# A change to a kernel

A Trainium2 kernel in raw Bass. Each change is traced through the code before it is run; then its result is given, and at the end why.

## The inputs

From the reference program:

~~~python
D_MODEL = 1024
BATCH = 1
SEQ = 512
DEPTH = 2
N_MIXERS = 2
CONV_CH = D_MODEL
CONV_KERNEL = 31
GMLP_CHUNK = 128
GMLP_GROUPS = 8
GMLP_DFF = 2 * D_MODEL
GMLP_HALF = GMLP_DFF // 2
GMLP_GROUP_CH = GMLP_HALF // GMLP_GROUPS
FFN_HIDDEN = 2816
FFN_CONV = 3
DEEPNORM_ALPHA = (2.0 * DEPTH) ** 0.25
DEEPNORM_BETA = (8.0 * DEPTH) ** -0.25
LN_EPS = 1e-5
N_CONV_LAYERS = (DEPTH + 1) // 2
N_GMLP_LAYERS = DEPTH // 2
kernel_name = "hybrid_conformer_gmlp_deepnorm"
_drawn_inputs = setup_inputs
def setup_inputs(seed: int = 0) -> dict:
    key = jax.random.key(seed)
    ks = iter(jax.random.split(key, 32))
    def nrm(shape, std):
        return jax.random.normal(next(ks), shape, jnp.float32) * std
    def xavier_out(shape):
        fan_in, fan_out = shape[-2], shape[-1]
        return nrm(shape, DEEPNORM_BETA * (2.0 / (fan_in + fan_out)) ** 0.5)
    na, nb, d = N_CONV_LAYERS, N_GMLP_LAYERS, D_MODEL
    inp = {}
    inp["x"] = nrm((BATCH, SEQ, d), 1.0)
    inp["conv_w_in"] = nrm((na, d, 2 * CONV_CH), d ** -0.5)
    inp["conv_b_in"] = nrm((na, 2 * CONV_CH), 0.02)
    inp["conv_w_dw"] = nrm((na, CONV_KERNEL, CONV_CH), CONV_KERNEL ** -0.5)
    inp["conv_b_dw"] = nrm((na, CONV_CH), 0.02)
    inp["conv_ln_g"] = 1.0 + nrm((na, CONV_CH), 0.05)
    inp["conv_ln_b"] = nrm((na, CONV_CH), 0.02)
    inp["conv_w_out"] = xavier_out((na, CONV_CH, d))
    inp["conv_b_out"] = nrm((na, d), 0.02)
    inp["gmlp_w_in"] = nrm((nb, d, GMLP_DFF), d ** -0.5)
    inp["gmlp_b_in"] = nrm((nb, GMLP_DFF), 0.02)
    inp["gmlp_ln_g"] = 1.0 + nrm((nb, GMLP_HALF), 0.05)
    inp["gmlp_ln_b"] = nrm((nb, GMLP_HALF), 0.02)
    inp["gmlp_w_s"] = nrm((nb, GMLP_GROUPS, GMLP_CHUNK, GMLP_CHUNK), 0.5 * GMLP_CHUNK ** -0.5)
    inp["gmlp_b_s"] = 1.0 + nrm((nb, GMLP_GROUPS, GMLP_CHUNK), 0.1)
    inp["gmlp_w_out"] = xavier_out((nb, GMLP_HALF, d))
    inp["gmlp_b_out"] = nrm((nb, d), 0.02)
    inp["ffn_w_up"] = nrm((DEPTH, d, 2 * FFN_HIDDEN), d ** -0.5)
    inp["ffn_b_up"] = nrm((DEPTH, 2 * FFN_HIDDEN), 0.02)
    inp["ffn_w_dw"] = nrm((DEPTH, FFN_CONV, 2 * FFN_HIDDEN), FFN_CONV ** -0.5)
    inp["ffn_b_dw"] = nrm((DEPTH, 2 * FFN_HIDDEN), 0.02)
    inp["ffn_w_down"] = xavier_out((DEPTH, FFN_HIDDEN, d))
    inp["ffn_b_down"] = nrm((DEPTH, d), 0.02)
    inp["norm1_g"] = 1.0 + nrm((DEPTH, d), 0.05)
    inp["norm1_b"] = nrm((DEPTH, d), 0.02)
    inp["norm2_g"] = 1.0 + nrm((DEPTH, d), 0.05)
    inp["norm2_b"] = nrm((DEPTH, d), 0.02)
    return inp
def setup_inputs(seed=0):
    import zlib
    import numpy as np
    out = dict(_drawn_inputs(seed))
    spreads = {}
    factors = {'conv_b_in': 8.0,
     'conv_b_dw': 6.127,
     'conv_ln_g': 4.127,
     'conv_ln_b': 8.0,
     'conv_b_out': 4.019,
     'gmlp_b_in': 8.0,
     'gmlp_ln_g': 8.0,
     'gmlp_ln_b': 42.643,
     'gmlp_b_out': 4.05,
     'ffn_b_up': 5.427,
     'ffn_b_dw': 5.555,
     'ffn_b_down': 2.798,
     'gmlp_b_s': 2.877}
    for name, (base, spread) in spreads.items():
        noise = np.random.default_rng([zlib.crc32(name.encode()), seed]).standard_normal(out[name].shape)
        drawn = base * np.exp(spread * noise) if base else spread * noise
        out[name] = __import__('jax').numpy.asarray(drawn.astype(out[name].dtype))
    for name, factor in factors.items():
        out[name] = (out[name] * factor).astype(out[name].dtype)
    return out
~~~

## The kernel

This version passes the check below. Parts that the changes do not touch are left out, as marked.

~~~python
import concourse.bass as bass
from concourse import mybir
P = 128
D = 1024
SEQ = 512
DEPTH = 2
NT = SEQ // P
KD = D // P
HID = 2816
KH = HID // P
KQ = KH // 2
HALF = 512
# ... lines 13 to 19 left out
UNIT = 1024
# ... lines 21 to 23 left out
U_CONV_OUT = U_CONV_IN + 2 * KD
# ... lines 25 to 38 left out
LEAD = 3
FIRST = 2
SLICE = 2
# ... lines 42 to 63 left out
BY_DMA = range(LEAD + 2, U_CONV_OUT + 2)
LO_DMAS = [[LEAD + 2], [LEAD + 3], [LEAD + 4]] + [[u, u + 1] for u in range(LEAD + 5, U_CONV_OUT, 2)] + [[U_CONV_OUT], [U_CONV_OUT + 1]]
LO_DMA = {u: d for d in LO_DMAS for u in d}
HCOLS = SEQ // 2
HALVES = [slice(0, HCOLS), slice(HCOLS, SEQ)]
HT = NT // 2
ROOT_AT = 8
# ... lines 71 to 77 stand in the diff
CHUNKS = (slice(0, S_TO // 2), slice(S_TO // 2, S_TO))
AHEAD = 4
SUMS_FROM, SUMS_OVER = 6, 34
SUM_DMAS = [6 * len(range(j, KQ, AHEAD)) + (KQ % 2 if j == (KQ - 1) % AHEAD else 0) for j in range(AHEAD)]
# ... lines 82 to 98 left out
def build_trunk(nc, x_tm_d, x_fm_d, weights_d, params_d, rows_d, spatial_d, out_d):
# ... lines 100 to 129 left out
    xh = place("xh", [P, KD, SEQ], f32r)
    xl = place("xl", [P, KD, SEQ], f32r)
# ... lines 132 to 149 left out
    made = place("made", [P, 8, KQ, HQ], f32, h0)
# ... lines 151 to 153 left out
    a11, a21, a12, a22 = [slot_of(made, i) for i in (2, 4, 5, 7)]
    a11h, a11l, a12h, a12l = [slot_of(parts, i) for i in (1, 0, 6, 3)]
    n5, n5h, n5l = slot_of(made, 4), slot_of(parts, 1), slot_of(parts, 4)
    s2, s2h, s2l = slot_of(made, 2), slot_of(parts, 6), slot_of(parts, 3)
    s4, s4h, s4l = slot_of(made, 5), slot_of(parts, 0), slot_of(parts, 5)
    v7, v7h, v7l = slot_of(made, 2), slot_of(parts, 1), slot_of(parts, 2)
    a22h, a22l = slot_of(parts, 6), slot_of(parts, 7)
    sum4h, sum4l, v2h, v2l = [parts[:, i, S_ROWS, :].rearrange("p k n -> p (k n)") for i in T_SLOTS]
# ... lines 162 to 168 stand in the diff
    p165 = [place(f"p165_{t}", [P, HALF], f32, h0 + o) for t, o in enumerate((33792, 35840))]
    at[0] = h0 + 8 * quarter
    assert at[0] <= nc.sbuf_usable_end, (at[0], nc.sbuf_usable_end)
    hend = at[0]
# ... lines 173 to 197 left out
    bh = place("bh", [P, UNIT], f32r, h0 + T_SLOTS[0] * slot_size + row2)
    bl = place("bl", [P, UNIT], f32r, h0 + T_SLOTS[1] * slot_size + row2)
    scaled_up = place("scaled_up", [P, D], f32, h0 + T_SLOTS[2] * slot_size + row2)
    squares_up = place("squares_up", [P, D], f32, h0 + T_SLOTS[3] * slot_size + row2)
# ... lines 202 to 215 left out
    ps = nc.alloc_psum_tensor("ps", [P, 8, 512], f32)
    sem = nc.alloc_semaphore
# ... lines 218 to 235 left out
    x_hi = sem("x_hi")
    x_lo = sem("x_lo")
# ... lines 238 to 278 left out
    t_sum = sem("t_sum")
    t_hi = sem("t_hi")
    t_lo = sem("t_lo")
    s_sum = sem("s_sum")
    s_hi = sem("s_hi")
    s_lo = sem("s_lo")
# ... lines 285 to 292 stand in the diff
    h_lo = sem("h_lo")
    w_copied = [sem(f"w_copied{i}") for i in range(KQ)]
    w_sum = [sem(f"w_sum{j}") for j in range(AHEAD)]
    a_sum = sem("a_sum")
    s4_sum = sem("s4_sum")
# ... lines 298 to 325 left out
    XC = X0 + 2 * KD
    XN = [XC + 2 * NT * (n + 1) for n in range(3)]
# ... lines 328 to 336 left out
    B0 = [0, 0, 4, 4]
    B1 = [4, 4, 0, 0]
    def split_at(u):
# ... lines 340 to 345 left out
        if u >= LATE:
            k = slice(2 * (u - LATE), 2 * (u - LATE) + 2)
            return xh[:, k, :].rearrange("p k n -> p (k n)"), xl[:, k, :].rearrange("p k n -> p (k n)")
# ... lines 349 to 378 left out
    def strassen_pair(u):
        for layer in range(DEPTH):
            i, c = divmod(u - U_UP[layer], 4)
            if S_FROM <= i < S_TO and c >= 2:
                return layer * NS + i - S_FROM, c
# ... lines 384 to 386 left out
    def quarter_of(x, k, t):
        return x[:, 4 * k:4 * k + 4, t * HQ:(t + 1) * HQ]
    def group(g):
        return slice(g * GROUP, min((g + 1) * GROUP, KQ))
    def products_at(n):
        return B0[n], B0[n] + 2, B1[n], B1[n] + 2, B0[n], B0[n] + 2, B1[n] + 2
# ... lines 393 to 403 left out
        for layer in range(DEPTH):
# ... lines 405 to 414 left out
    def _(eng):
# ... lines 416 to 423 left out
        for k in range(KD):
            if k % SLICE == 0:
                cols = slice(k * P, (k + SLICE) * P)
# ... lines 427 to 462 left out
    def _(eng):
# ... lines 464 to 477 left out
        eng.affine_select(out=ident[:, :], in_=ident[:, :], compare_op=ALU.not_equal, fill=1.0, base=0,
                          pattern=[[-1, P]], channel_multiplier=1).then_inc(const_ok, 1)
# ... lines 480 to 509 left out
        eng.affine_select(out=diagf[1][:, 0:n, :], in_=w, compare_op=ALU.is_equal, fill=0.0,
                          base=0, pattern=[[0, n], [-1, P]], channel_multiplier=1).then_inc(diag_p, 1)
# ... lines 512 to 542 left out
        first, second = slice(0, HALF), slice(HALF, UNIT)
# ... lines 544 to 583 left out
        def up_sums(layer):
            eng.wait_ge(x_lo, XN[2 * layer])
# ... lines 586 to 592 left out
        eng.affine_select(out=wsraw[:, :, :], in_=wsraw[:, :, :], compare_op=ALU.is_ge, fill=0.0,
                          base=0, pattern=[[0, GROUPS], [1, P]], channel_multiplier=-1).then_inc(ws_m, 1)
# ... lines 595 to 604 left out
        eng.tensor_scalar(veps[:, t:t + 1], sqs[:, t:t + 1], 1.0 / D, eps_gap, ALU.mult, ALU.subtract).then_inc(eps_ok, 1)
        root(k, t, 1)
    @block.scalar
    def _(eng):
        def his(units):
            for u in units:
                if u < UNITS:
                    wait_split(eng, u)
                    eng.wait_ge(raw_in[u % RAW], loads_of(u % RAW) + u // RAW * 16)
                    eng.activation(split_at(u)[0], raw[:, u % RAW, :], ACT.Copy).then_inc(w_hi, 1)
                    if u in BY_DMA:
                        eng.activation(split_at(u)[1], raw[:, u % RAW, :], ACT.Copy, scale=-1.0).then_inc(w_neg, 1)
# ... lines 617 to 625 left out
        for k in range(KD):
# ... lines 627 to 632 left out
            eng.activation(xh[:, k, :], xraw[:, k, :], ACT.Copy).then_inc(x_hi, 1)
# ... lines 634 to 636 left out
        def diagonals(j, taps):
            for q in taps:
                c = j * TAPS + PE_FROM[j] + q
                w = par[:, C_CDW_W + c:C_CDW_W + c + 1]
                if j < KD - 1:
                    if j > 2 and q < PE_TAPS[j - 2]:
                        eng.wait_ge(dw_pe, j - 2)
                    last = eng.activation(diagf[j % 2][:, q, :], ident[:, :], ACT.Copy, scale=w)
                else:
                    eng.wait_ge(dw_ok, 2)
                    eng.activation(diagh[:, q, :], ident[:, :], ACT.Copy, scale=w)
                    last = eng.activation(diagl[:, q, :], ident[:, :], ACT.Copy, scale=dwl[:, c:c + 1])
                diag_left[j] -= 1
                if diag_left[j] == 0:
                    last.then_inc(diag, 1)
        def begun(j, k, bank):
# ... lines 653 to 655 left out
            eng.activation(ps[:, bank, :], glu[:, j % 2, k:k + SEQ], ACT.Copy, scale=par[:, c:c + 1]).then_inc(own_ok, 1)
        def products(j, first, last):
            for i in range(first, last):
# ... lines 659 to 669 left out
                eng.activation(dst, glu[:, j % 2, k:k + SEQ], ACT.Copy, scale=par[:, c:c + 1]).then_inc(gp_prod, 1)
        def last_products(h, first, last):
            j = KD - 1
            for i in range(first, last):
# ... lines 674 to 687 left out
                eng.activation(dst, glu[:, j % 2, k:k + HCOLS], ACT.Copy, scale=par[:, c:c + 1]).then_inc(gp_prod, 1)
        def ct_out(j):
            eng.wait_ge(ct_pe, j + 1)
            eng.activation(ctm[:, :, j * P:(j + 1) * P],
                           ps[:, CT, :].rearrange("p (t n) -> p t n", t=NT), ACT.Copy).then_inc(ct_ok, 1)
        def last_ct_out(h):
            eng.wait_ge(ct_stat, h + 1)
            eng.activation(ctm[:, h * HT:(h + 1) * HT, D - P:D],
                           ps[:, CT, HALVES[h]].rearrange("p (t n) -> p t n", t=HT), ACT.Copy).then_inc(ct_ok, 1)
# ... lines 697 to 710 left out
        his([LEAD + 1, LEAD + 2])
        products(0, 4, 5)
        his([LEAD + 3])
# ... lines 714 to 716 left out
        his([LEAD + 4])
        for j in range(1, CHAINED):
# ... lines 719 to 724 left out
            if j == 2:
                eng.wait_ge(bo1_in, 16)
                eng.activation(brow[:, :], brow[:, :], ACT.Copy, scale=1.0 / ALPHA).then_inc(bo1_ok, 1)
# ... lines 728 to 733 left out
            his([2 * j + LEAD + 3])
            products(j, GP_TAPS[j] - 1, GP_TAPS[j])
            if j + 1 < CHAINED:
                his([2 * j + LEAD + 4])
# ... lines 738 to 752 left out
        eng.activation(gluh[:, 1, PAD:CW], glu[:, 1, PAD:CW], ACT.Copy).then_inc(glu_hi, 1)
# ... lines 754 to 757 left out
        his([U_CONV_OUT + 1])
        ct_out(KD - 2)
        last_products(1, 4, LAST_GP[1])
        his([U_CONV_OUT + 2])
        last_ct_out(0)
        ahead = {3: U_CONV_OUT + 3, 11: U_CONV_OUT + 4, 13: U_CONV_OUT + 5, 15: U_CONV_OUT + 6}
        for i in range(2 * KD):
            h, k = divmod(i, KD)
            eng.wait_ge(zt, i + 1)
            if i >= 2:
                eng.wait_ge(x_lo, X0 + i - 1)
# ... lines 769 to 771 left out
            eng.activation(xh[:, k, HALVES[h]], slb[:, i % 2, HALVES[h]], ACT.Copy).then_inc(x_hi, 1)
            if i == 6:
                last_ct_out(1)
            if i in ahead:
                his([ahead[i]])
        his(range(U_CONV_OUT + 7, U_UP0 + 2))
        eng.wait_ge(res0_ok, 16 * NT)
        row(brow[:, :], R_BO2, bo_in)
        def squared(n, t):
            eng.wait_ge(mean_ok, n * NT + t + 1)
            eng.activation(squares_at[n][:, :], res[:, t, :], ACT.Square, bias=negm[:, t:t + 1],
                           accum_out=sqs[:, t:t + 1]).then_inc(sq_ok, 1)
        def block_hi(n, t, q):
# ... lines 785 to 790 stand in the diff
                    block_hi(n, t - 1, 0)
                squared(n, t)
                if n < 3:
                    if t > 0:
# ... lines 795 to 800 stand in the diff
        def ffn_up(layer, u0, bank0):
            first_tap = PAD_TAPS * (layer + 1) + 2 * LATER * KH * layer
            slot0 = IN_RING.index(u0 + RING) % RING
            if layer == 0:
                eng.wait_ge(tapb_ok, 2)
            other = 4 - bank0
            x_bank, y_bank = ps[:, bank0 + 3, 0:HQ], ps[:, bank0 + 2, 0:HQ]
            z_second = ps[:, other + 1, 0:HQ]
            two, three = [(slot0 + c) % RING for c in (2, 3)]
            raw2, raw3 = [(u0 + c) % RAW for c in (2, 3)]
            m0 = layer * NS - S_FROM
            pads = ((gpad, g_in), (vpad, v_in))
            in_banks = (ps[:, other + 2, :], ps[:, other + 3, :])
            in_sbuf = (gacc[:, :], vacc[:, :])
            def ahead(i, c):
                slot, part = (slot0 + c + LEAD) % RING, (u0 + c + LEAD) % RAW
                eng.wait_ge(w_used, i * 4 + (u0 + c + LEAD - RING + 1))
                eng.wait_ge(raw_in[part], i * 16 + loads_of(part) + 16 * ((u0 + c + LEAD) // RAW))
                eng.activation(wh[:, slot, :], raw[:, part, :], ACT.Copy).then_inc(w_hi, 1)
# ... lines 820 to 839 left out
            def high(i, q):
                eng.wait_ge(pr, i * 2 + (q + layer * KH + 1))
                h, f = ((a11h, a11), (a12h, a12))[q]
                eng.activation(h[:, bass.ds(i, 1), :], f[:, bass.ds(i, 1), :], ACT.Copy).then_inc(h_hi, 1)
            def regular(i, split, accs, last=False):
                for q in range(2):
                    split(2 * q)
                    started(i, q, 0, accs)
                    split(2 * q + 1)
                    started(i, q, 1, accs)
                    gate(i, q, accs)
                if last:
                    for q in range(2):
                        high(i, q)
            def kept(v, t, bank):
                eng.activation(held[v][t], bank, ACT.Copy).then_inc(snap, 1)
            def second(i):
                eng.wait_ge(raw_in[raw3], i * 16 + loads_of(raw3) + 16 * ((u0 + 3) // RAW))
                eng.activation(v2h, raw[:, raw3, HALF:UNIT], ACT.Copy).then_inc(w_hi, 1)
            def token_parts(js):
                for j in js:
                    eng.wait_ge(t_sum, T_SUMS * layer + T_ENDS[j])
                    eng.activation(t_h[j], t_f[j], ACT.Copy).then_inc(t_hi, 1)
            def strassen(i, more, between=None):
                eng.wait_ge(w_used, i * 4 + u0)
                eng.wait_ge(s_sum, i * 4 + (4 * m0 + 2))
                eng.activation(wh[:, three, :], raw[:, raw3, :], ACT.Copy).then_inc(s_hi, 1)
                eng.wait_ge(s_sum, i * 4 + (4 * m0 + 3))
                eng.activation(sum2h[:, :], raw[:, raw2, 0:HALF], ACT.Copy).then_inc(s_hi, 1)
                eng.wait_ge(s_sum, i * 4 + (4 * m0 + 4))
                eng.activation(sum4h, raw[:, raw2, HALF:UNIT], ACT.Copy).then_inc(s_hi, 1)
                started(i, 0, 0, in_banks)
                if between:
                    between()
                ahead(i, 1)
                started(i, 0, 1, in_banks)
                eng.wait_ge(st_pe, i * 5 + (5 * m0 + 1))
                kept(0, 0, x_bank)
                gate(i, 0, in_banks)
                ahead(i, 2)
# ... lines 880 to 883 left out
                ahead(i, 3)
# ... lines 885 to 888 left out
                products_read(i, 1)
                for v, (buf, signal) in enumerate(pads):
                    eng.wait_ge(st_rd, i * 4 + (4 * m0 + 2 * v + 2))
                    eng.activation(in_banks[v], buf[:, FPAD:], ACT.Identity, scale=par[:, bass.ds(newest_at(i, 1, v), 1)],
# ... lines 893 to 905 stand in the diff
                    eng.wait_ge(pr, 2 * S_TO + layer * KH)
                if c in (1, 3):
# ... lines 908 to 914 stand in the diff
                strassen(i, True)
            strassen(S_TO - 1, False)
            regular(KQ - 1, highs, in_sbuf, True)
        def ffn_down(layer, n, u0, rows):
            def hi_of(to, of, g):
                eng.activation(to[:, group(g), :], of[:, group(g), :], ACT.Copy).then_inc(a_hi, 1)
            for i in range(3 * KQ):
                his([u0 + LEAD + i])
                if i == ROWS_AT:
                    rows()
                if i == KQ:
                    eng.wait_ge(c_rd, READS * layer + R_P1 + 2)
                    eng.activation(p16[:, :, :], ps[:, B0[n]:B0[n] + 2, :], ACT.Copy).then_inc(u_ok, 1)
# ... lines 928 to 945 left out
            if n == 3:
                eng.wait_ge(norm_in, 32 * 4)
                eng.wait_ge(q_ok, 4 * DEPTH)
                eng.activation(ps[:, GROW_BANK:GROW_BANK + 2, :], grow[:, :].rearrange("p (b n) -> p b n", b=2),
                               ACT.Copy).then_inc(grow_ok, 1)
            his([u0 + 3 * KQ + 3])
            if n == 3:
                his([u0 + 3 * KQ + 4, u0 + 3 * KQ + 5])
            squared(n, 0)
            if n < 3:
                his([u0 + 3 * KQ + 4])
            eng.wait_ge(sq_ok, n * NT + 1)
            squared(n, 1)
            if n < 3:
                his([u0 + 3 * KQ + 5])
                his([U_GV, U_GV + 1])
                block_hi(n, 0, 0)
                block_hi(n, 0, 1)
                his([U_GV + 2, U_GV + 3])
# ... lines 965 to 999 left out
        for h in range(2):
            for t in range(NT):
                eng.wait_ge(v_ev, h * NT + t + 1)
                eng.activation(vtm[:, t, h * HALF:(h + 1) * HALF], vtm[:, t, h * HALF:(h + 1) * HALF], ACT.Gelu).then_inc(v_gelu, 1)
                if h == 0:
                    his([U_GV + 4 + t])
            if h == 0:
                row(glb[:, :], R_GLB, gm_in)
                his(range(U_GU, U_GU + LEAD))
        his([U_GU + LEAD])
        eng.wait_ge(ws_m, 1)
        eng.activation(wsp[:, :, 0, :], wsraw[:, :, :], ACT.Copy).then_inc(ws_hi, 1)
# ... lines 1012 to 1014 left out
        for j in range(KD - 1):
            gelu_u(j)
            his([U_GU + 4 + j])
            if j < NT:
                eng.wait_ge(v_n, j + 1)
                eng.activation(vh[:, j, :], vtm[:, j, :], ACT.Copy).then_inc(v_hi, 1)
        eng.wait_ge(res_ok, NT)
        row(brow[:, :], R_BO4, bo_in)
        for g in range(GROUPS):
# ... lines 1024 to 1026 left out
            eng.activation(xh[:, g, :], uu[:, g, :], ACT.Copy).then_inc(us_hi, 1)
            if g == 0:
                gelu_u(KD - 1)
            if g == 1:
                his([U_GOUT + 3])
            if g % 2 and g >= 3:
                his([U_GOUT + 4 + (g - 3) // 2])
# ... lines 1034 to 1038 left out
    def _(eng):
        def los(units):
            for u in units:
                if u < UNITS:
                    wait_split(eng, u)
                    eng.wait_ge(w_hi, u + 1)
                    h, l = split_at(u)
                    eng.tensor_tensor(l, raw[:, u % RAW, :], h.bitcast(f32), ALU.subtract).then_inc(w_lo, 1)
# ... lines 1047 to 1054 left out
        for k in range(KD):
# ... lines 1056 to 1064 left out
            eng.tensor_tensor(xl[:, k, :], xraw[:, k, :], xh[:, k, :].bitcast(f32), ALU.subtract).then_inc(x_lo, 1)
# ... lines 1066 to 1068 left out
        eng.tensor_tensor(dwl[:, :], par[:, C_CDW_W:C_CDW_W + KD * TAPS], dwh[:, :].bitcast(f32), ALU.subtract).then_inc(dw_ok, 1)
# ... lines 1070 to 1075 left out
        def gated_low(j):
            eng.wait_ge(glu_hi, j + 2 - KD)
            eng.tensor_tensor(glul[:, j % 2, PAD:CW], glu[:, j % 2, PAD:CW], gluh[:, j % 2, PAD:CW].bitcast(f32),
                              ALU.subtract).then_inc(glu_lo, 1)
# ... lines 1080 to 1134 left out
        for bank in SIXTH:
# ... lines 1136 to 1141 left out
        eng.scalar_tensor_tensor(out=cbuf[:, j % 2, :], in0=gsum[:, j % 2, :], scalar=par[:, c:c + 1],
                                 in1=ps[:, CHAIN[j % 2], :], op0=ALU.add, op1=ALU.add).then_inc(conv_c, 1)
# ... lines 1144 to 1164 left out
        def normalized(h, part):
            for t in range(h * HT, (h + 1) * HT):
                c = ctm[:, t, ZC_PARTS[part] * P:ZC_PARTS[part + 1] * P]
                eng.tensor_scalar(c, c, mv[:, t, 0:1], rstd[:, t:t + 1], ALU.subtract, ALU.mult).then_inc(zc, 1)
        def own_taps(h):
# ... lines 1170 to 1183 left out
            half = gsum[:, j % 2, HALVES[h]]
            for part in own:
                n = stat(eng.tensor_tensor(half, part, half, ALU.add))
# ... lines 1187 to 1200 left out
        ahead = {2: U_CONV_OUT + 2, 4: U_CONV_OUT + 3, 11: U_CONV_OUT + 4, 13: U_CONV_OUT + 5, 15: U_CONV_OUT + 6}
        for i in range(2 * KD):
            h, k = divmod(i, KD)
            eng.wait_ge(x_hi, X0 + i + 1)
            eng.tensor_tensor(xl[:, k, HALVES[h]], slb[:, i % 2, HALVES[h]], xh[:, k, HALVES[h]].bitcast(f32),
                              ALU.subtract).then_inc(x_lo, 1)
# ... lines 1207 to 1222 left out
            if i in ahead:
                los([ahead[i]])
        los(range(U_CONV_OUT + 7, U_UP0 + 2))
        def half_sum(n, t, h):
            r = res[:, t, h * HALF:(h + 1) * HALF]
            bank = (B1 if h else B0)[n] + t
# ... lines 1229 to 1239 left out
        def second_half(n, t, u_end):
# ... lines 1241 to 1255 left out
            last = n == 3 and t == NT - 1
            for c in ((slice(0, HALF), slice(HALF, D)) if last else (slice(0, D),)):
                eng.scalar_tensor_tensor(out=res[:, t, c], in0=scaled_at[n][:, c], scalar=rstd[:, t:t + 1], in1=brow_n[:, c],
                                         op0=ALU.mult, op1=ALU.add).then_inc(x_ok, 1)
        def block_lo(n, t):
            for q in range(2):
                eng.wait_ge(x_hi, XC + n * 2 * NT + 2 * t + q + 1)
                eng.tensor_tensor(xl[:, 4 * q:4 * q + 4, t * P:(t + 1) * P],
                                  ps[:, B0[n] + 2 * (t % 2) + q, :].rearrange("p (k n) -> p k n", k=4),
                                  xh[:, 4 * q:4 * q + 4, t * P:(t + 1) * P].bitcast(f32), ALU.subtract).then_inc(x_lo, 1)
        def norm(n, u_end):
            for t in range(NT):
                second_half(n, t, u_end)
                if n < 3 and t in (0, 2):
                    los([EARLY[n] + 2 + t // 2])
# ... lines 1271 to 1277 left out
        def low_row(layer, q):
            eng.wait_ge(h_hi, KH * layer + KH - 1 + q)
            h, l, f = ((a11h, a11l, a11), (a12h, a12l, a12))[q]
            row = slice(KQ - 1, KQ)
            eng.tensor_tensor(l[:, row, :], f[:, row, :], h[:, row, :].bitcast(f32), ALU.subtract).then_inc(h_lo, 1)
        def low_rows(layer, k):
            rows = CHUNKS[k]
            eng.wait_ge(h_hi, layer * KH + S_TO * (k + 1))
            for l, f, h in ((a11l, a11, a11h), (a12l, a12, a12h)):
                eng.tensor_tensor(l[:, rows, :], f[:, rows, :], h[:, rows, :].bitcast(f32), ALU.subtract).then_inc(h_lo, S_TO // 2)
        def second_difference(layer, first, last, done):
            eng.wait_ge(a_sum, 2 * KQ * layer + done)
            rows = slice(first, last)
            eng.tensor_tensor(s2[:, rows, :], n5[:, rows, :], a11[:, rows, :], ALU.subtract).then_inc(a_sum, last - first)
        def ffn_up(layer, u0, bank0):
            slot0 = IN_RING.index(u0 + RING) % RING
            first_tap = PAD_TAPS * (layer + 1) + 2 * LATER * KH * layer
            eng.wait_ge(x_ok, (2 * layer + 1) * NT)
            eng.memset(gpad[:, 0:FPAD], 0.0).then_inc(tap, PAD_TAPS // 2)
# ... lines 1297 to 1302 stand in the diff
            raw2, raw3 = [(u0 + c) % RAW for c in (2, 3)]
            m0 = layer * NS - S_FROM
            pads = ((gpad, g_in), (vpad, v_in))
            in_banks = (ps[:, other + 2, :], ps[:, other + 3, :])
            in_sbuf = (gacc[:, :], vacc[:, :])
            def ahead(i, c):
                slot, part = (slot0 + c + LEAD) % RING, (u0 + c + LEAD) % RAW
                eng.wait_ge(w_hi, i * 4 + (u0 + c + LEAD + 1))
                eng.tensor_tensor(wl[:, slot, :], raw[:, part, :], wh[:, slot, :].bitcast(f32), ALU.subtract).then_inc(w_lo, 1)
# ... lines 1312 to 1321 left out
            def product(i, q, accs):
                eng.wait_ge(tap, i * 4 * LATER + (first_tap + 2 * LATER * q + 2 * LATER))
                eng.wait_ge(gs, i * 2 + (q + layer * KH + 1))
                both = made[:, 2:5:2, bass.ds(i, 1), :] if q == 0 else made[:, 5:8:2, bass.ds(i, 1), :]
                eng.tensor_tensor(both.rearrange("p s o n -> p s (o n)"), gacc[:, :].rearrange("p (s n) -> p s n", s=2),
                                  accs[1].rearrange("p (s n) -> p s n", s=2), ALU.mult).then_inc(pr, 1)
            def difference(i):
                eng.wait_ge(pr, i * 2 + (layer * KH + 2))
                eng.tensor_tensor(n5[:, bass.ds(i, 1), :], a21[:, bass.ds(i, 1), :], a22[:, bass.ds(i, 1), :],
                                  ALU.subtract).then_inc(a_sum, 1)
            def regular(i, split, accs):
                for q in range(2):
                    split(2 * q)
                    taps(i, q, 0, accs)
                    split(2 * q + 1)
                    taps(i, q, 1, accs)
                    product(i, q, accs)
                difference(i)
# ... lines 1340 to 1344 left out
            def second(i):
                eng.wait_ge(w_hi, i * 4 + (u0 + 4))
                eng.tensor_tensor(v2l, raw[:, raw3, HALF:UNIT], v2h.bitcast(f32), ALU.subtract).then_inc(w_lo, 1)
            a, b = raw[:, raw2, :], raw[:, raw3, :]
            q11, q12, q21, q22 = a[:, 0:HALF], a[:, HALF:UNIT], b[:, 0:HALF], b[:, HALF:UNIT]
            def first_sums(i):
                eng.wait_ge(w_lo, i * 4 + (u0 + 4 - len(BY_DMA)))
                eng.tensor_tensor(q22, q21, q22, ALU.add).then_inc(s_sum, 1)
                eng.tensor_tensor(q21, q11, q21, ALU.subtract).then_inc(s_sum, 1)
            def second_sums(i):
                eng.wait_ge(s_sum, i * 4 + (4 * m0 + 2))
# ... lines 1356 to 1373 stand in the diff
                    eng.wait_ge(t_hi, 4 * layer + n + 1)
                    eng.tensor_tensor(t_l[j], t_f[j], t_h[j].bitcast(f32), ALU.subtract).then_inc(t_lo, 1)
            def strassen(i, more, between=None):
                for n, (l, f, h) in enumerate(((wl[:, three, :], b, wh[:, three, :]), (sum2l[:, :], q11, sum2h[:, :]), (sum4l, q12, sum4h))):
                    eng.wait_ge(s_hi, i * 3 + (3 * m0 + n + 1))
                    eng.tensor_tensor(l, f, h.bitcast(f32), ALU.subtract).then_inc(s_lo, 1)
                taps(i, 0, 0, in_banks)
                if between:
                    between()
                ahead(i, 1)
                taps(i, 0, 1, in_banks)
                product(i, 0, in_banks)
                ahead(i, 2)
# ... lines 1387 to 1389 left out
                ahead(i, 3)
# ... lines 1391 to 1401 left out
                if more:
                    second_sums(i + 1)
                taps(i, 1, 0, in_banks)
                taps(i, 1, 1, in_banks)
# ... lines 1406 to 1425 stand in the diff
                strassen(i, True)
            strassen(S_TO - 1, False)
            def last_tiles(c):
                ahead(KQ - 1, c)
                if c == 2:
                    low_rows(layer, 0)
            regular(KQ - 1, last_tiles, in_sbuf)
# ... lines 1433 to 1439 left out
        def centred(n, t):
# ... lines 1441 to 1451 left out
            eng.scalar_tensor_tensor(out=scaled_of(n, t, slice(0, D)), in0=res[:, t, :], scalar=negm[:, t:t + 1], in1=g,
                                     op0=ALU.add, op1=ALU.mult).then_inc(nrm, 1)
        def normed(n, t):
            eng.wait_ge(nrm, n * NT + t + 1)
            eng.wait_ge(rstd_ok, ROOTS + n * NT + t + 1 + (NT if n >= 2 else 0))
            last = n == 3 and t == NT - 1
            for c in ((slice(0, HALF), slice(HALF, D)) if last else (slice(0, D),)):
                eng.scalar_tensor_tensor(out=res[:, t, c], in0=scaled_of(n, t, c), scalar=rstd[:, t:t + 1], in1=brow_n[:, c],
                                         op0=ALU.mult, op1=ALU.add).then_inc(x_ok, 1)
        def ffn_down(layer, n, u0):
# ... lines 1462 to 1470 left out
            def shared_sum(t):
                r12, r22 = res[:, t, HALF:D], res[:, NT // 2 + t, HALF:D]
                r21 = res[:, NT // 2 + t, 0:HALF]
                for r, part, op in ((r12, p165[t][:, :], ALU.subtract), (r22, p165[t][:, :], ALU.subtract), (r21, p16[:, t, :], ALU.add)):
                    eng.scalar_tensor_tensor(out=r, in0=r, scalar=ALPHA, in1=part, op0=ALU.mult, op1=op).then_inc(q_add, 1)
            def lo_of_part(to, of, high, g, at):
                eng.wait_ge(a_hi, at + 1)
                eng.tensor_tensor(to[:, group(g), :], of[:, group(g), :], high[:, group(g), :].bitcast(f32),
                                  ALU.subtract).then_inc(a_lo, 1)
            for i in range(3 * KQ):
# ... lines 1481 to 1485 left out
                if i == 2:
                    eng.wait_ge(h_lo, (layer + 1) * KH)
                    second_difference(layer, 0, S_TO // 2, KQ)
                if i == 3:
                    second_difference(layer, S_TO // 2, KQ, S_TO // 2 + KQ)
# ... lines 1491 to 1495 left out
                if i == 3 * KQ - 1:
                    if n == 3:
                        los([u0 + LEAD + i])
# ... lines 1499 to 1506 left out
                if n < 3 or i < 3 * KQ - 1:
                    los([u0 + LEAD + i])
                else:
                    los([u0 + LEAD + i + 1])
# ... lines 1511 to 1514 left out
                if i == 2 * KQ:
                    eng.wait_ge(w_used, u0 + 2 * KQ)
                    eng.wait_ge(u_ok, layer + 1)
                    for t in range(NT // 2):
                        eng.tensor_tensor(p16[:, t, :], ps[:, p6 + t, :], p16[:, t, :], ALU.add).then_inc(q_ok, 1)
                        eng.wait_ge(q_ok, 4 * layer + 2 * t + 1)
                        eng.tensor_tensor(p165[t][:, :], p16[:, t, :], ps[:, p5 + t, :], ALU.subtract).then_inc(q_ok, 1)
# ... lines 1522 to 1547 left out
            if n == 3:
# ... lines 1549 to 1570 left out
                eng.tensor_scalar(gap, shift, negm[:, NT - 1:NT], None, ALU.subtract).then_inc(last_v, 1)
                eng.wait_ge(last_v, 3)
                eng.scalar_tensor_tensor(out=eps_gap, in0=gap, scalar=gap, in1=eps_half, op0=ALU.mult,
                                         op1=ALU.subtract).then_inc(last_v, 1)
# ... lines 1575 to 1609 left out
        for h in range(2):
            for t in range(NT):
# ... lines 1612 to 1615 left out
                cols = slice(h * HALF, (h + 1) * HALF)
                eng.tensor_tensor(vtm[:, t, cols], ps[:, 4 - 4 * h + t, :], gvrow[:, cols], ALU.add).then_inc(v_ev, 1)
# ... lines 1618 to 1633 left out
        for t in range(NT):
# ... lines 1635 to 1643 left out
            eng.tensor_tensor(vl[:, t, :], vtm[:, t, :], vh[:, t, :].bitcast(f32), ALU.subtract).then_inc(v_lo, 1)
            if t == 0:
                eng.wait_ge(ws_hi, 1)
                eng.tensor_tensor(wsp[:, :, 1, :], wsraw[:, :, :], wsp[:, :, 0, :].bitcast(f32), ALU.subtract).then_inc(ws_lo, 1)
# ... lines 1648 to 1664 left out
        for g in range(GROUPS):
            eng.wait_ge(us_hi, g + 1)
            eng.tensor_tensor(xl[:, g, :], uu[:, g, :], xh[:, g, :].bitcast(f32), ALU.subtract).then_inc(us_lo, 1)
# ... lines 1668 to 1679 left out
    def _(eng):
        def up(w, bank, cols=slice(0, SEQ), tiles=range(KD)):
# ... lines 1682 to 1695 left out
        def down_by_k(u0, n, bank, st_h, st_l, k0, kn, before=None):
# ... lines 1697 to 1705 left out
        def down_by_block(u0, n, bank, st_h, st_l, k0, kn, after, before=None):
# ... lines 1707 to 1725 left out
        def first_units():
            for k in range(KD):
                s, cols = k // SLICE, slice(k * P, (k + 1) * P)
# ... lines 1729 to 1734 left out
                for u in range(FIRST):
                    eng.matmul(ps[:, u, :], wh[:, u, cols], xh[:, k, :], start=(k == 0), stop=False)
# ... lines 1737 to 1741 left out
                for u in range(FIRST):
                    eng.matmul(ps[:, u, :], wl[:, u, cols], xh[:, k, :], start=False, stop=False)
                eng.wait_ge(x_lo, k + 1)
                for u in range(FIRST):
                    mm = eng.matmul(ps[:, u, :], wh[:, u, cols], xl[:, k, :], start=False, stop=(k == KD - 1))
# ... lines 1747 to 1818 left out
        last_taps(0, {11: lambda: to_tm(KD - 2)})
        last_taps(1, {3: lambda: last_to_tm(0), 15: lambda: to_fm(0), 17: lambda: to_fm(1)})
        def block_fm(n, t):
            eng.wait_ge(x_ok, n * NT + t + 1)
# ... lines 1823 to 1828 stand in the diff
                    mm = eng.transpose(ps[:, B0[n] + 2 * (t % 2) + q, k * P:(k + 1) * P],
                                       res[:, t, (4 * q + k) * P:(4 * q + k + 1) * P], ident[:, :])
                mm.then_inc(xt, 1)
        def after(n):
            def f(t):
# ... lines 1834 to 1836 left out
        def wait_x(n, t):
            eng.wait_ge(x_lo, XC + n * 2 * NT + 2 * (t + 1))
# ... lines 1839 to 1844 left out
        for i in range(2 * KD):
# ... lines 1846 to 1851 left out
            eng.wait_ge(x_lo, X0 + i + 1)
            for t in range(h * HT, (h + 1) * HT):
                mm = down(u, c, t, 0, xh, xl, k, k == 0, k == KD - 1)
# ... lines 1855 to 1858 left out
        down_by_block(U_CONV_OUT + 4, 4, 4, xh, xl, 0, KD, after(0))
        def ffn(layer, n, u_up, u_down):
            mid = SEQ // 2
            wait_x(n - 1, 1)
            for c in range(3):
# ... lines 1864 to 1866 left out
                up(split_at(u_up + c), B1[n - 1] + c, slice(0, mid))
            wait_x(n - 1, NT - 1)
            for c in range(4):
                eng.wait_ge(*lo_of(u_up + c))
                up(split_at(u_up + c), B1[n - 1] + c, slice(mid if c < 3 else 0, SEQ)).then_inc(w_used, 1)
            slot0 = IN_RING.index(u_up + RING) % RING
            bank0, other = B1[n - 1], B0[n - 1]
            x_bank, y_bank = ps[:, bank0 + 3, 0:HQ], ps[:, bank0 + 2, 0:HQ]
            z_first, z_second = ps[:, other, 0:HQ], ps[:, other + 1, 0:HQ]
            m0 = layer * NS - S_FROM
            two, three = [(slot0 + c) % RING for c in (2, 3)]
            b11, b21, b22 = [[quarter_of(x, k, t) for x in (xh, xl)] for k, t in ((0, 0), (1, 0), (1, 1))]
            b_t = [(t_h[j], t_l[j]) for j in range(4)]
            first, second = slice(0, HALF), slice(HALF, UNIT)
            def regular_unit(i, c):
                eng.wait_ge(w_lo, i * 4 + (u_up + c + 1 - len(BY_DMA)))
                eng.wait_ge(v_in if c % 2 else g_in, i * 2 + (KH * layer + c // 2 - 1))
                slot = (slot0 + c) % RING
                up((wh[:, slot, :], wl[:, slot, :]), bank0 + c).then_inc(w_used, 1)
# ... lines 1886 to 1892 left out
            def strassen_units(i, begins=False):
                eng.wait_ge(w_lo, i * 4 + (u_up + 3 - len(BY_DMA)))
                eng.wait_ge(v_in, i * 2 + KH * layer)
                part(x_bank, wh[:, two, first], wl[:, two, first], b11, True).then_inc(st_pe, 1)
                part(z_first, wh[:, two, second], wl[:, two, second], b21, True).then_inc(w_used, 1)
# ... lines 1898 to 1906 left out
                    eng.wait_ge(t_lo, 4 * layer + 4)
                part(z_second, v2h, v2l, b_t[3], True).then_inc(st_pe, 1)
                eng.wait_ge(s_lo, i * 3 + (3 * m0 + 3))
                eng.wait_ge(snap, i * 4 + (4 * m0 + 2))
# ... lines 1911 to 1919 stand in the diff
            with eng.Fori(S_FROM + 1, S_TO) as i:
                for c in range(2):
                    regular_unit(i, c)
                strassen_units(i)
            for c in range(4):
                regular_unit(KQ - 1, c)
            p1, p2, p5, p6, p3, p7, p4 = products_at(n)
            read = READS * layer
            def product(u, c, bank, h, l, i, first, last):
                w_h, w_l = split_at(u)
                cols = slice(c * HALF, (c + 1) * HALF)
                for t in range(NT // 2):
                    s_h, s_l = h[:, i, t * P:(t + 1) * P], l[:, i, t * P:(t + 1) * P]
                    eng.matmul(ps[:, bank + t, :], s_h, w_h[:, cols], start=first, stop=False)
                    eng.matmul(ps[:, bank + t, :], s_h, w_l[:, cols], start=False, stop=False)
                    mm = eng.matmul(ps[:, bank + t, :], s_l, w_h[:, cols], start=False, stop=last)
                return mm
            for i in range(KQ):
                eng.wait_ge(*lo_of(u_down + i))
                eng.wait_ge(h_lo, layer * KH + (2 * KQ - 1 if i == KQ - 1 else S_TO if i < S_TO // 2 else 2 * S_TO))
                product(u_down + i, 0, p1, a11h, a11l, i, i == 0, i == KQ - 1)
                eng.wait_ge(h_lo, layer * KH + (2 * KQ if i == KQ - 1 else S_TO if i < S_TO // 2 else 2 * S_TO))
# ... lines 1942 to 1963 left out
            def fourth(i, tiles):
                u = u_down + 3 * KQ + i // 2
                h, l = split_at(u)
                cols = slice(i % 2 * HALF, (i % 2 + 1) * HALF)
# ... lines 1968 to 1970 left out
                for t in tiles:
                    s_h, s_l = a22h[:, i, t * P:(t + 1) * P], a22l[:, i, t * P:(t + 1) * P]
                    eng.matmul(ps[:, p4 + t, :], s_h, h[:, cols], start=(i == 0), stop=False)
                    eng.matmul(ps[:, p4 + t, :], s_h, l[:, cols], start=False, stop=False)
                    mm = eng.matmul(ps[:, p4 + t, :], s_l, h[:, cols], start=False, stop=(i == KQ - 1))
# ... lines 1976 to 2003 left out
        down_by_block(U_GV, 4, 4, xh, xl, 0, KD, last_block, lambda t: wait_x(1, t))
        down_by_k(U_GV + 4, 4, 0, xh, xl, 0, KD)
# ... lines 2006 to 2033 left out
        down_by_k(U_GOUT, 4, 4, xh, xl, 0, KD, gated)
        down_by_block(U_GOUT + 4, 4, 0, xh, xl, 0, KD, after(2))
# ... lines 2036 to 2050 left out
    for layer in range(DEPTH):
# ... lines 2052 to 2086 left out
~~~

## The check

Each version is built for the chip and then run in the instruction-level simulator with its race detector on. The run must end, and the outputs must be finite and agree with the reference within bounds. A version can fail by a data race, a semaphore race, a deadlock, NaN or inf, wrong values, a read of memory that it has not written, or a refusal by the build. The simulator fills memory that was never written with NaN and refuses most reads of bytes that still belong to an earlier tile. The race detector takes semaphore waits and drains, with what follows from them, as order. Queue order serves between TensorE's matmuls and transposes, except in the row-tile case below; on another engine it does not order a compute instruction's write after an earlier compute instruction's read, whatever the distance. It also counts as data races, when nothing orders them, two engines on one PSUM bank and 32-partition quadrant, reads included; two matmuls from different row tiles of one tiling mode into one bank and quadrant; and two Pool instructions in which different Q7 cores both read or both write the same 16 partitions, the cores being counted from each operand's start partition. A wait on an engine's compute instruction covers its earlier compute instructions. Most reads of SBUF or PSUM bytes last written under another tensor's name are refused, padding included.

## Change 1, to the kernel above

~~~diff
--- before.py
+++ after.py
@@ -71,7 +71,7 @@
 HALF_AT = 2
 FIFTH_AT = (3, KD + 1)
 HQ = SEQ // 2
-S_FROM, S_TO = 2, 10
+S_FROM, S_TO = 1, 10
 NS = S_TO - S_FROM
 T_SLOTS = (0, 1, 3, 6)
 S_ROWS, TF_ROWS, TH_ROWS = slice(0, 2), slice(2, 6), slice(6, 10)
@@ -162,7 +162,7 @@
     t_f = [made[:, i, TF_ROWS, :] for i in T_SLOTS]
     t_l = [parts[:, i, TF_ROWS, :] for i in T_SLOTS]
     t_h = [parts[:, i, TH_ROWS, :] for i in T_SLOTS]
-    t_part = [made[:, i, TH_ROWS, :] for i in T_SLOTS]
+    x_f = [made[:, i, TH_ROWS, :] for i in T_SLOTS[2:]]
     (g_first, g_second), (v_first, v_second) = [[made[:, i, KQ - 1, :] for i in pair] for pair in (T_SLOTS[:2], T_SLOTS[2:])]
     held = ((g_first, g_second), (v_first, v_second))
     p16 = place("p16", [P, 2, HALF], f32, s0 + 8192)
@@ -285,8 +285,9 @@
     st_pe = sem("st_pe")
     snap = sem("snap")
     st_rd = sem("st_rd")
-    T_SUMS = 10
-    T_ENDS = (3, 5, 10, 7)
+    x_kept = sem("x_kept")
+    T_SUMS = 6
+    T_ENDS = (2, 4, 6, 5)
     gs = sem("gs")
     pr = sem("pr")
     h_hi = sem("h_hi")
@@ -785,6 +786,10 @@
             eng.wait_ge(xt, 2 * (n * NT + t) + q + 1)
             eng.activation(xh[:, 4 * q:4 * q + 4, t * P:(t + 1) * P],
                            ps[:, B0[n] + 2 * (t % 2) + q, :].rearrange("p (k n) -> p k n", k=4), ACT.Copy).then_inc(x_hi, 1)
+        def block_kept(n, t, q):
+            eng.wait_ge(x_lo, XC + n * 2 * NT + 2 * t + q + 1)
+            eng.activation(x_f[q][:, :, t * P:(t + 1) * P],
+                           ps[:, B0[n] + 2 * (t % 2) + q, :].rearrange("p (k n) -> p k n", k=4), ACT.Copy).then_inc(x_kept, 1)
         def norm(n):
             for t in range(NT):
                 if n < 3 and t > 0:
@@ -795,6 +800,9 @@
                         block_hi(n, t - 1, 1)
                     if t in (0, 2):
                         his([EARLY[n] + 2 + t // 2])
+                    if 0 < t <= NT // 2:
+                        block_kept(n, t - 1, 0)
+                        block_kept(n, t - 1, 1)
             if n < 3:
                 block_hi(n, NT - 1, 0)
                 block_hi(n, NT - 1, 1)
@@ -893,13 +901,13 @@
                                    bias=par[:, bass.ds(column(i, 1, v) + C_FDW_B, 1)]).then_inc(signal, 1)
                 gate(i, 1, in_banks)
             def first_strassen(c):
-                ahead(S_FROM - 1, c)
+                if c:
+                    his([u0 + c + LEAD])
                 if c == 0:
                     eng.wait_ge(bo_in, 16 * (2 * layer + 1))
                     eng.activation(brow[:, :], brow[:, :], ACT.Copy, scale=1.0 / ALPHA).then_inc(br_ok, 1)
                 if c == 3:
                     second(S_FROM)
-                    token_parts((0, 1))
             def highs(c):
                 ahead(KQ - 1, c)
                 if c == 1:
@@ -908,7 +916,7 @@
                     rows = CHUNKS[c // 2]
                     for h, f in ((a11h, a11), (a12h, a12)):
                         eng.activation(h[:, rows, :], f[:, rows, :], ACT.Copy).then_inc(h_hi, S_TO // 2)
-            regular(0, lambda c: his([u0 + c + LEAD] if c else []), in_banks)
+            token_parts((0, 1))
             regular(S_FROM - 1, first_strassen, in_banks)
             strassen(S_FROM, True, lambda: token_parts((3, 2)))
             with eng.Fori(S_FROM + 1, S_TO - 1) as i:
@@ -1297,6 +1305,18 @@
             eng.memset(vpad[:, 0:FPAD], 0.0).then_inc(tap, PAD_TAPS // 2)
             eng.wait_ge(tap, first_tap)
             other = 4 - bank0
+            half = NT // 2
+            eng.wait_ge(x_kept, NT * (layer + 1))
+            for j, q, f, needs in ((0, 0, x_f[0], 0), (1, 1, t_f[0], 2)):
+                for t in range(half):
+                    cols = slice(t * P, (t + 1) * P)
+                    if needs:
+                        eng.wait_ge(t_sum, T_SUMS * layer + t + 1)
+                    eng.tensor_tensor(t_f[j][:, :, cols], ps[:, other + 2 * t + q, :].rearrange("p (k n) -> p k n", k=4),
+                                      f[:, :, cols], ALU.subtract).then_inc(t_sum, 1)
+            eng.wait_ge(t_sum, T_SUMS * layer + 4)
+            eng.tensor_tensor(t_f[3], x_f[1], t_f[1], ALU.subtract).then_inc(t_sum, 1)
+            eng.tensor_tensor(t_f[2], t_f[1], x_f[0], ALU.subtract).then_inc(t_sum, 1)
             x_bank, y_bank = ps[:, bank0 + 3, 0:HQ], ps[:, bank0 + 2, 0:HQ]
             z_first = ps[:, other, 0:HQ]
             two, three = [(slot0 + c) % RING for c in (2, 3)]
@@ -1356,18 +1376,6 @@
                 eng.tensor_tensor(q11, q22, q11, ALU.subtract).then_inc(s_sum, 1)
                 eng.wait_ge(s_sum, i * 4 + (4 * m0 + 3))
                 eng.tensor_tensor(q12, q12, q11, ALU.subtract).then_inc(s_sum, 1)
-            b11, b21, b12, b22 = [[quarter_of(x, k, t).bitcast(f32) for x in (xh, xl)] for k, t in ((0, 0), (1, 0), (0, 1), (1, 1))]
-            token_sums = ((t_f[0], b12[0], b11[0], ALU.subtract, 0), (t_part[0], b12[1], b11[1], ALU.subtract, 0),
-                          (t_f[0], t_f[0], t_part[0], ALU.add, 2),
-                          (t_f[1], b22[0], t_f[0], ALU.subtract, 3), (t_f[1], t_f[1], b22[1], ALU.add, 4),
-                          (t_f[3], b21[0], t_f[1], ALU.subtract, 5), (t_f[3], t_f[3], b21[1], ALU.add, 6),
-                          (t_f[2], b22[0], b12[0], ALU.subtract, 0), (t_part[2], b22[1], b12[1], ALU.subtract, 0),
-                          (t_f[2], t_f[2], t_part[2], ALU.add, 9))
-            def token_sum(first, last):
-                for out, a, b, op, needs in token_sums[first:last]:
-                    if needs:
-                        eng.wait_ge(t_sum, T_SUMS * layer + needs)
-                    eng.tensor_tensor(out, a, b, op).then_inc(t_sum, 1)
             def token_parts(ns):
                 for n in ns:
                     j = (0, 1, 3, 2)[n]
@@ -1406,20 +1414,14 @@
                 product(i, 1, in_banks)
                 difference(i)
             def first_strassen(c):
-                ahead(S_FROM - 1, c)
-                if c == 0:
-                    token_sum(8, 10)
+                if c:
+                    los([u0 + c + LEAD])
+                if c in (1, 2):
+                    token_parts((c - 1,))
                 if c == 3:
                     second(S_FROM)
                     first_sums(S_FROM)
                     second_sums(S_FROM)
-                    token_parts((0, 1))
-            def first_tiles(c):
-                if c:
-                    los([u0 + c + LEAD])
-                token_sum(2 * c, 2 * c + 2)
-            eng.wait_ge(x_lo, XN[2 * layer])
-            regular(0, first_tiles, in_banks)
             regular(S_FROM - 1, first_strassen, in_banks)
             strassen(S_FROM, True, lambda: token_parts((2, 3)))
             with eng.Fori(S_FROM + 1, S_TO - 1) as i:
@@ -1823,6 +1825,8 @@
             for q in range(2):
                 if t >= 2:
                     eng.wait_ge(x_lo, XC + n * 2 * NT + 2 * (t - 2) + q + 1)
+                    if n != 1:
+                        eng.wait_ge(x_kept, n // 2 * NT + 2 * (t - 2) + q + 1)
                 elif t == 0 and q == 0:
                     eng.wait_ge(mean_ok, n * NT + 1)
                 for k in range(4):
@@ -1911,9 +1915,6 @@
                 part(y_bank, sum4h, sum4l, b22, False).then_inc(st_pe, 1)
                 eng.wait_ge(snap, i * 4 + (4 * m0 + 3))
                 part(x_bank, wh[:, three, first], wl[:, three, first], b_t[2], False).then_inc(w_used, 1)
-            with eng.Fori(1, S_FROM) as i:
-                for c in range(4):
-                    regular_unit(i, c)
             for c in range(2):
                 regular_unit(S_FROM, c)
             strassen_units(S_FROM, True)
~~~

### Trace

1. The hunks in order.
- `S_FROM` 2→1, so `NS` 8→9 and every `m0` moves.
- `t_part` goes; `x_f` is `made` slots 3 and 6, rows 6:10.
- Semaphore `x_kept` is new; `T_SUMS` becomes 6 and `T_ENDS` (2,4,6,5).
- ScalarE gains `block_kept`, called in `norm` at t = 1, 2.
- ScalarE `ffn_up`: `token_parts((0, 1))` moves ahead of the first tile, and tile 0 becomes the first Strassen lead-in.
- VectorE `ffn_up`: six sums, four reading the transpose banks, run before any tile. The old ten-entry table and `first_tiles` go, with the wait `x_lo, XN[2 * layer]`.
- TensorE: `block_fm` waits on `x_kept`; the `Fori(1, S_FROM)` is removed.

2. Algebra of the sums. Layer 0 has n=0, B0=0, bank0=4, other=0. Transposes of token tile t go to banks 2*(t%2)+q, so tiles 2 and 3 end in banks 0,1 and 2,3. The new loop reads `other + 2 * t + q`: j=0 reads banks 0 and 2 (tokens 256..511, q=0), giving t_f[0] = b12 - b11. j=1 reads banks 1 and 3, giving t_f[1] = b22 - t_f[0]. Then t_f[3] = b21 - t_f[1]. The last is t_f[1] - b11 = b22 - b12, equal to the old table's t_f[2]. Layer 1: n=2, B0=4, bank0=0, other=4, the same pattern. Values agree.

3. Who fills `x_f`? `block_kept(n, t - 1, q)` for t=1,2 copies tiles 0 and 1 of both q: four increments, columns 0:128 and 128:256, rows [P,4,128] against the bank's `(k n)` view. Full cover. VectorE waits `x_kept, NT * (layer + 1)`: 4, then 8. For this count `norm` must run only for n=0 and n=2. The calls are left out, but `ffn_down` carries its own `squared` and `block_hi` calls for n=1 and 3, and the TensorE guard `n != 1` matches. TensorE thresholds: n=0 gives 1,2 for t=2 and 3,4 for t=3; n=2 gives 5..8. Each precedes the overwrite of the bank just copied.

4. Does `block_kept` collide with VectorE in a bank? It waits `x_lo` at 2t+q+1, which is `block_lo` of the same tile and q. VectorE's next read is q+1, another bank. Tile 2 in bank 0 is transposed only after `x_kept`, so no later `block_lo` reaches that bank early. The Trainium skill's PSUM page counts even read against read as a collision, and this wait separates them.

5. Can the new wait deadlock? ScalarE at t=1 has issued `squared(n,1)` and both `block_hi` of tile 0, then stalls until VectorE runs `block_lo(n,0)`. VectorE's `block_lo(n,0)` needs x_hi 1,2, already issued. Trouble needs `block_lo(n,0)` to sit behind something wanting what ScalarE issues after that wait, such as `block_hi` of tile 1 or `squared(n,2)`. The `block_lo` calls are left out, so that place is not visible. TensorE tile 2 transposes wait on x_lo and x_kept of tile 0, both obtainable before `squared(n,2)` under the natural order. At t=2 the same shape holds for tile 1. No printed line makes a cycle.

6. Do the VectorE reads of banks 0..3 meet another engine? Transposes of tile 3 are ordered by the x_hi wait inside `block_lo(n,3)`, assuming the omitted `norm` lines call it before `ffn_up`; its x_lo counts are required by `XN`. ScalarE next writes `in_banks`, banks other+2 and other+3, in `started(0, ...)`. Ahead of it stands `token_parts((0, 1))`, waiting t_sum 2 and then 4, and sum 4 is the last PSUM reader. Thus bank 3 is free when ScalarE writes. TensorE first writes `z_first` and `z_second` in `strassen_units(1)`, behind `v_in`, which comes from ScalarE after that wait.

7. Read-after-write inside the sums. j=1,t=0 waits t_sum 1; t=1 waits 2; each matches its column block of t_f[0]. Before sum 5 the wait is 4, covering t_f[1]; sum 6 needs t_f[1] and x_f[0] only. Each operation has one PSUM input and one SBUF input, fp32: legal.

8. Overwrites in slots. `t_h` is rows 6:10 of slots 0,1,3,6, so t_h[2] lies on x_f[0] and t_h[3] on x_f[1]. x_f[0] is last read by sum 6, and T_ENDS[2]=6. x_f[1] is last read by sum 5, and T_ENDS[3]=5. t_h[0], t_h[1] touch no `x_f`.

9. `t_l[j]` overwrites `t_f[j]` on VectorE, where queue order does not protect earlier reads. t_l[0] at c=1: t_f[0] was read by sums 3,4, covered by the `t_sum` 4 wait. t_l[1] at c=2: t_f[1] was read by sums 5,6, and neither `t_hi` 2 nor ScalarE's t_sum 4 covers sum 6. Between them stands `product(0, 0)`, with `eng.wait_ge(tap, ... + 2 * LATER)`; those taps include VectorE instructions issued after sum 6, and a wait on one covers the earlier ones. For t_l[3], t_l[2] the order is (2,3) mapped to j=3,2, equal to ScalarE's (3,2), with t_hi 3 and 4; again later taps precede.

10. Earlier contents. `scaled_up` and `squares_up` start at `row2` of slots 3 and 6 and are 4096 bytes. If `row2` is two rows they fill 2:6, clear of x_f in 6:10. t_f[3] and t_f[2] now land on them sooner, but after `x_ok, (2 * layer + 1) * NT`, hence after all norm reads, including ScalarE squares feeding rstd. `bh`/`bl` under t_f[0], t_f[1]: any conv or gMLP output unit held there is finished before x_ok of tile 3, and an up unit there would have conflicted already with the old first sum. Which other tensor once lived at slots 3 and 6 rows 6:10 is in omitted `place` lines; the new write there comes earlier than before, a residual risk.

11. Strassen lead-in with i=0. `his([u0+c+3])` for c=1..3 yields units u0+4..u0+6; u0+3 was made in the norm. `second(1)` then makes u0+7, and VectorE waits w_hi 4+u0+4 = u0+8: agrees. `first_sums(1)` waits the count including u0+7. s_sum: 4+4*(-1)+2 = 2, right for the first; layer 1 has m0=8, i=1 gives 36+..., matching 9 pairs times 4. Middle i=5, layer 0: 4*5-4 = 16, four pairs done. Last i=9: 32, eight done. st_pe, snap and s_hi scale alike.

12. TensorE: units 0..3 explicit, then `regular_unit(1, 0..1)`, `strassen_units(1, True)`, Fori 2..9, then tile 10. The removed Fori would be empty. w_used at unit u0+8: `ahead(1,1)` waits u0+5, the prior occupant u0+4. ScalarE's brow scaling moves to tile 0 and still waits bo_in. The DMA loop that uses `strassen_pair` is left out; `strassen_pair` follows `NS`.

13. Weighing. No printed line yields a fault. The riskiest access is VectorE reading banks other+2 and other+3 just before ScalarE reuses them, closed by ScalarE's `token_parts((0, 1))` waiting t_sum 4. Next is the in-place t_l[1], closed by the tap wait in `product`. Remaining doubt is the omitted place of `block_lo` and earlier tenants of the `x_f` bytes. The forecast is a pass.

Verdict before the run: it passes the check (chance of passing: 79 in 100).

### Result

The version passed the check. It also gave the right result on a Trainium2 chip.

## Why change 1 passed

A near version failed with a data race:

~~~text
PsumBankConflict: PSUM bank conflict (core 0): Activation READ(ps) and the earlier DVE READ(ps) both use PSUM bank 0, partitions 0-31, and nothing orders them: the earlier instruction is DVE instruction #251 and engine Activation is only synchronized with DVE instructions through #249.
Prior Instruction I-3805 : DVE TensorTensor wait:S[x_hi]>=25 out=[dt.float32r@xl_64_set:[[4096, 128], [512, 4], [1, 128]]] in=[dt.float32@ps_set:[[4096, 128], [1, 512]], dt.float32@xh_63_set:[[4096, 128], [512, 4], [1, 128]]] op=AluOpType.subtract  update:S[x_lo]++1
[cut]
~~~

From that version to this one:

~~~diff
--- before.py
+++ after.py
@@ -788,4 +788,5 @@
                            ps[:, B0[n] + 2 * (t % 2) + q, :].rearrange("p (k n) -> p k n", k=4), ACT.Copy).then_inc(x_hi, 1)
         def block_kept(n, t, q):
+            eng.wait_ge(x_lo, XC + n * 2 * NT + 2 * t + q + 1)
             eng.activation(x_f[q][:, :, t * P:(t + 1) * P],
                            ps[:, B0[n] + 2 * (t % 2) + q, :].rearrange("p (k n) -> p k n", k=4), ACT.Copy).then_inc(x_kept, 1)
@@ -798,9 +799,9 @@
                     if t > 0:
                         block_hi(n, t - 1, 1)
+                    if t in (0, 2):
+                        his([EARLY[n] + 2 + t // 2])
                     if 0 < t <= NT // 2:
                         block_kept(n, t - 1, 0)
                         block_kept(n, t - 1, 1)
-                    if t in (0, 2):
-                        his([EARLY[n] + 2 + t // 2])
             if n < 3:
                 block_hi(n, NT - 1, 0)
~~~

The easiest place to break is the transpose bank that ScalarE copies while VectorE still subtracts from it. `block_lo` reads `ps[:, B0[n] + 2 * (t % 2) + q, :]`, and the new `block_kept` reads the same bank. The deciding rule is in the check and on the Trainium skill's PSUM page: two engines on one bank and quadrant conflict, reads included. `block_kept` first waits `x_lo, XC + n * 2 * NT + 2 * t + q + 1`, the increment of that very subtraction.

The near version lacked this wait. Its message gives the VectorE read, `x_hi>=25` on bank 0, which fits `block_lo(0, 0)` with q=0. The ScalarE partner is likely `block_kept(0, 0, 0)`; the cut message does not name its output.

The wait could also make the place of `his` matter, depending on where `block_lo` stands. At t=2, `los` stands in VectorE's `norm` before the left-out lines and needs that `his`. If `block_lo(n, 1)` follows it there, a `block_kept` wait placed before `his` would close a cycle (not run).

On the far side, `block_fm` waits on `x_kept` before transposing tiles 2 and 3. VectorE's sums wait `x_kept, NT * (layer + 1)`. ScalarE's `token_parts((0, 1))` waits `t_sum` 2, then 4, before it writes `in_banks`.

The trace in hindsight. The forecast was right. Step 4 decided it: it tied `block_kept` to the `x_lo` of the same tile and q, exactly what the near version lacked. Step 7 is false in "Each operation has one PSUM input and one SBUF input": four of the six have that; the sums into `t_f[3]` and `t_f[2]` read SBUF twice. Step 3 is wrong in giving `ffn_down` `block_hi` calls for n=3: the printed ones stand under `if n < 3`; this does not change its count. Step 5 said of t=2 "the same shape holds" and never looked at `his` standing before `block_kept`. Steps 5 and 6 rested on the left-out `block_lo` calls, step 9 on left-out tap lines, step 10 on `row2` and unseen tenants, and step 12 on a `RING` of 4 that is not printed. The pass settles the doubts about `block_lo` order and earlier tenants of `x_f` for this version.

To carry over. When a change adds a second engine's read of a PSUM bank and quadrant, check that a wait or an explicit drain, with what follows from it, orders it before or after the other engine's read there, and that nothing the other engine needs first is queued behind a new wait.
